# A change to a kernel

A Trainium2 kernel in raw Bass. Each change is traced through the code before it is run; then its result is given, and at the end why.

## The inputs

From the reference program:

~~~python
D_MODEL = 1024
BATCH = 1
SEQ = 512
DEPTH = 2
DEC_BATCH = 1
DEC_SEQ = 32
PAST_LEN = 128
CHUNK = 64
N_EVEN = (DEPTH + 1) // 2
N_ODD = DEPTH // 2
ALPHA = (2 * DEPTH) ** 0.25
BETA = (8 * DEPTH) ** -0.25
LN_EPS = 1e-5
D_MIX = D_MODEL
GLA_HEADS = 4
GLA_DV = D_MIX // 2 // GLA_HEADS
GLA_DK = GLA_DV // 2
GLA_GATE_RANK = 16
GLA_GATE_TAU = 16.0
POOL_GROUPS = 4
POOL_WIDTH = D_MIX // 2
POOL_CH = POOL_WIDTH // POOL_GROUPS
POOL_WINDOWS = (2, 4, 8, 16)
POOL_HIST = 15
D_IN_EVEN = 2 * GLA_HEADS * GLA_DK + 2 * GLA_HEADS * GLA_DV + GLA_GATE_RANK + POOL_WIDTH
MLA_HEADS = 8
MLA_NOPE = 64
MLA_ROPE = 32
MLA_V = 64
MLA_Q_RANK = 256
MLA_KV_RANK = 128
ROPE_THETA = 10000.0
ATTN_Q_BLOCK = 128
MLA_SCALE = (MLA_NOPE + MLA_ROPE) ** -0.5
GMLP_GROUPS = 4
GMLP_WIDTH = D_MIX - MLA_HEADS * MLA_V
GMLP_CH = GMLP_WIDTH // GMLP_GROUPS
GMLP_CHUNK = 128
D_IN_ODD = MLA_Q_RANK + MLA_KV_RANK + MLA_ROPE + 2 * GMLP_WIDTH
N_GROUPS = 4
EXPERTS_PER_GROUP = 8
TOP_K = 2
~~~

The reference program's inputs, by name, type and shape:

~~~text
x_prompt: float32 [1, 512, 1024]
x_sample: float32 [1, 32, 1024]
state_gla: float32 [1, 1, 4, 64, 128]
state_pool: float32 [1, 1, 15, 512]
cache_mla_ckv: float32 [1, 1, 128, 128]
cache_mla_kpe: float32 [1, 1, 128, 32]
w_in_even: float32 [1, 1024, 2064]
w_gate_up: float32 [1, 16, 256]
b_gate: float32 [1, 256]
gla_norm_g: float32 [1, 128]
pool_w: float32 [1, 4, 128, 128]
pool_scale: float32 [1, 512]
w_out_even: float32 [1, 1024, 1024]
w_in_odd: float32 [1, 1024, 1440]
mla_q_norm_g: float32 [1, 256]
mla_w_uq: float32 [1, 256, 768]
mla_kv_norm_g: float32 [1, 128]
mla_w_uk: float32 [1, 128, 512]
mla_w_uv: float32 [1, 128, 512]
gmlp_norm_g: float32 [1, 512]
gmlp_norm_b: float32 [1, 512]
gmlp_ws: float32 [1, 4, 128, 128]
gmlp_bs: float32 [1, 4, 128]
w_out_odd: float32 [1, 1024, 1024]
ln_mix_g: float32 [2, 1024]
ln_mix_b: float32 [2, 1024]
router_group_w: float32 [2, 1024, 4]
router_group_b: float32 [2, 4]
router_expert_w: float32 [2, 1024, 32]
router_expert_b: float32 [2, 32]
expert_w1: float32 [2, 32, 1024, 256]
expert_w3: float32 [2, 32, 1024, 256]
expert_w2: float32 [2, 32, 256, 1024]
ln_ffn_g: float32 [2, 1024]
ln_ffn_b: float32 [2, 1024]
~~~

## The kernel

This version passes the check below. Parts that the changes do not touch are left out, as marked.

~~~python
import concourse.bass as bass
from concourse import mybir
from contextlib import ExitStack
import numpy as np
F32 = mybir.dt.float32
I32 = mybir.dt.int32
U32 = mybir.dt.uint32
ALU = mybir.AluOpType
ACT = mybir.ActivationFunctionType
AX = mybir.AxisListType
P = 128
DM = 1024
KT = DM // P
SEQ, DEC, PAST = 512, 32, 128
TOK = SEQ + DEC
ROWS = [128, 128, 128, 128, 32]
NT = len(ROWS)
# ... lines 18 to 20 left out
NE, DE = 32, 256
NG, EPG = 4, 8
# ... lines 23 to 29 left out
ORDERS = [[4, 0, 1, 2, 3], [0, 1, 2, 3, 4]]
HALF = DM // 2
MH, MN, MR, MV = 8, 64, 32, 64
QW, QR = MN + MR, 256
AW, MW = QR + P + MR, 512
SCALE = float((MN + MR) ** -0.5)
GH, GK, GV, GR = 4, 64, 128, 16
# ... lines 37 to 39 left out
    table[name] = a
def constant_table():
# ... lines 42 to 51 left out
    for layer, order in enumerate(ORDERS):
# ... lines 53 to 63 left out
        before = (i[:, None] - P) > (i[None, :] - w)
# ... lines 65 to 78 left out
    at, places = 0, {}
    for g in ("all", "route", "even", "rope"):
        first = at
# ... lines 82 to 86 left out
class Constants:
    def __init__(self, nc, ctx, S, group, name):
        first, width = S.places["group " + group]
        self.places, self.tile = S.places, ctx.enter_context(nc.sbuf_tensor(name, [P, width], F32))
        self.source = S.d["constants"][:, first:first + width]
    def __call__(self, name):
        at, width = self.places[name]
        return self.tile[:, at:at + width]
class Stage(ExitStack):
# ... lines 96 to 98 left out
    def sb(self, name, shape, dt=F32):
        return self.enter_context(self.nc.sbuf_tensor(self.prefix + name, shape, dt))
    def sem(self, name):
        self.sems.append(self.nc.alloc_semaphore(self.prefix + "s_" + name))
        return self.sems[-1]
# ... lines 104 to 111 left out
        self.sem, self.n = sem, 0
# ... lines 113 to 116 left out
class Norm:
    def __init__(self, nc, sb, sem, name, ring=2, by_act=False):
# ... lines 119 to 148 left out
    def centre(self, dve, t, n, src):
        V, i = self.nc.vector, t % self.ring
        V.scalar_tensor_tensor(src[0:n, :], src[0:n, :], self.mv[0:n, i, 0:1], self.g[0:n, :], ALU.subtract, ALU.mult).then_inc(self.centred, 1)
    def finish(self, dve, t, n, src, dst):
# ... lines 153 to 155 left out
        V.scalar_tensor_tensor(dst[0:n, :], src[0:n, :], self.rstd[0:n, i:i + 1], self.b[0:n, :], ALU.mult, ALU.add).then_inc(self.done, 1)
    def scalar(self, act, t, n, src=None):
        A, i = self.nc.scalar, t % self.ring
        act.wait_ge(self.var, t + 1)
        A.activation(self.rstd[0:n, i:i + 1], self.ve[0:n, i:i + 1], ACT.Sqrt).then_inc(self.root, 1)
        if self.by_act and t < NT - 1:
            act.wait_ge(self.root, t + 1)
            A.activation(self.shift[0:n, i:i + 1], self.neg[0:n, i:i + 1], ACT.Copy, scale=self.rstd[0:n, i:i + 1]).then_inc(self.shifted, 1)
            act.wait_ge(self.shifted, t + 1)
            A.activation(src[0:n, :], src[0:n, :], ACT.Identity, bias=self.shift[0:n, i:i + 1], scale=self.rstd[0:n, i:i + 1]).then_inc(self.scaled, 1)
    def pool(self, pool, t, n, src, dst):
        G, i = self.nc.gpsimd, t % self.ring
        if t < NT - 1:
            if self.by_act:
                pool.wait_ge(self.scaled, t + 1)
                G.tensor_tensor(src[0:n, :], src[0:n, :], self.g[0:n, :], ALU.mult).then_inc(self.gained, 1)
                pool.wait_ge(self.gained, t + 1)
                G.tensor_tensor(dst[0:n, :], src[0:n, :], self.b[0:n, :], ALU.add).then_inc(self.done, 1)
# ... lines 174 to 176 left out
            G.tensor_scalar(src[0:n, :], src[0:n, :], self.rstd[0:n, i:i + 1], None, ALU.mult).then_inc(self.scaled, 1)
            pool.wait_ge(self.scaled, t + 1)
            G.tensor_tensor(dst[0:n, :], src[0:n, :], self.b[0:n, :], ALU.add).then_inc(self.done, 1)
class Weights(Stage):
# ... lines 181 to 183 left out
        self.S, self.layer, self.more = S, layer, None
# ... lines 185 to 190 left out
    def at(self, j):
# ... lines 192 to 197 left out
    def load13(self, sp, e, j):
        for i, name in enumerate(("expert_w1", "expert_w3")):
            sp.dma_start(self.w13(j)[:, i, :, :, :], self.S.d[name][self.layer, bass.ds(e, 1), :, :].rearrange("e (h p k) n -> p (e h) k n", h=2, k=4)).then_inc(self.in13[j], 16)
    def load2(self, sp, e, j):
        sp.dma_start(self.w2(j), self.S.d["expert_w2"][self.layer, bass.ds(e, 1), :, :].rearrange("e (p f) n -> p (e f) n", f=2)).then_inc(self.in2[j], 16)
    def load_first(self, sp, places):
        for m in places:
            self.load13(sp, m, m)
            self.load2(sp, m, m)
class Logits:
    FIRST = 2 * (Weights.W13 + Weights.W2)
    def __init__(self, nc, S, W, order, banks):
        self.nc, self.S, self.W, self.order, self.banks = nc, S, W, order, banks
# ... lines 211 to 221 stand in the diff
        for h in range(2):
            m = 2 * i + h
            if m >= 4:
                pe.wait_ge(self.copied, m - 3)
            for q in range(4):
# ... lines 227 to 229 left out
    def copy(self, act, i):
        n = ROWS[self.order[i]]
        for h in range(2):
# ... lines 233 to 236 left out
            self.nc.scalar.activation(self.ring[:, i % 2, 4 * h:4 * h + 4, 0:n], self.S.bank[self.banks[m % 4]][:].rearrange("p (k n) -> p k n", k=4)[:, :, 0:n],
                                      ACT.Copy).then_inc(self.copied, 1)
    def place(self, i, n):
        return self.S.bank[7 if i < NT - 1 else 6][0:n, i * 36:(i + 1) * 36]
    def product(self, pe, i):
        n = ROWS[self.order[i]]
        if i == 0:
            pe.wait_ge(self.loaded, 32)
# ... lines 245 to 251 left out
        for h, bank in enumerate((lower, upper)):
# ... lines 253 to 262 left out
    for i, (y, width) in enumerate(parts):
        cols = slice(i * width, (i + 1) * width)
        ins = V.scalar_tensor_tensor(s[0:n, cols], x_tok[0:n, t, cols], ALPHA, y, ALU.mult, ALU.add)
# ... lines 266 to 274 left out
class RowNorm:
# ... lines 276 to 291 left out
    def finish(self, dve, i, n, src, dst):
        V, r = self.nc.vector, i % self.ring
        self.link(dve, V.scalar_tensor_tensor(src[0:n, :], src[0:n, :], self.mv[0:n, r, 0:1], self.g[0:n, :], ALU.subtract, ALU.mult))
        V.scalar_tensor_tensor(dst[0:n, :], src[0:n, :], self.rstd[0:n, r:r + 1], self.b[0:n, :], ALU.mult, ALU.add).then_inc(self.done, 1)
# ... lines 296 to 298 left out
        for h, bank in enumerate((lower, upper)):
# ... lines 300 to 306 left out
def even_mixer(nc, S, W):
    bank, x_tok, ident = S.bank, S.x_tok, S.ident("ident")
# ... lines 309 to 317 left out
    R = W.logits = Logits(nc, S, W, ORDERS[0], [0, 1, 4, 5])
    with Stage(nc, "m0_") as ctx:
        sb, sem = ctx.sb, ctx.sem
        C = Constants(nc, ctx, S, "even", "m0_const")
# ... lines 322 to 350 left out
        rs, rh, rq = sb("rs", [P, GH]), sb("rh", [P, GH]), sb("rq", [P, GH])
# ... lines 352 to 358 left out
        x_in, c_in, g_in, up_in, small, ln_in = [sem(f"x_in{i}") for i in range(3)], sem("c_in"), sem("g_in"), sem("up_in"), sem("small"), sem("ln_in")
        w_in = [sem(f"w_in{c}") for c in range(4)]
        wo_in = sem("wo_in")
        p_xT, a_xT, p_g, a_g = sem("p_xT"), sem("a_xT"), sem("p_g"), sem("a_g")
        p_in, in_sb = sem("p_in"), sem("in_sb")
# ... lines 364 to 366 left out
        p_y, d_y, d_zero, d_gn, d_one = sem("p_y"), sem("d_y"), sem("d_zero"), sem("d_gn"), sem("d_one")
        dch, ach = Chain(sem("d_chain")), Chain(sem("a_chain"))
        block = ctx.enter_context(nc.Block(no_gpsimd_drain=True))
        D = S.d
        @block.sync
        def _(sp):
            sp.dma_start(S.ident.tile[:], S.ident.source).then_inc(c_in, 16)
            sp.dma_start(x_tok[:, 0:2, :], D["x_prompt"][0, 0:256, :].rearrange("(t p) d -> p t d", p=P)).then_inc(x_in[0], 16)
            sp.dma_start(x_tok[:, 2:4, :], D["x_prompt"][0, 256:512, :].rearrange("(t p) d -> p t d", p=P)).then_inc(x_in[1], 16)
            sp.dma_start(x_tok[0:DEC, 4, :], D["x_sample"][0]).then_inc(x_in[2], 16)
            win = D["w_in_even"][0].rearrange("(k p) n -> p k n", p=P)
            sp.wait_ge(d_zero, 1)
            sp.dma_start(wg[:, :, 0:GR], win[:, :, GCOL:GCOL + GR]).then_inc(g_in, 16)
            for c in range(4):
                sp.dma_start(w[c], win[:, :, COLS[c]:COLS[c] + 512]).then_inc(w_in[c], 16)
            sp.dma_start(wo[:], D["w_out_even"][0].rearrange("(k p) n -> p k n", p=P)).then_inc(wo_in, 16)
# ... lines 383 to 385 left out
            for j, dst in ((1, S.o["gla_state_sample"]), (4, S.o["gla_state_prompt"])):
                sp.wait_ge(d_st, CDONE[j + 1])
                src = state_s if j == 1 else state
# ... lines 389 to 396 left out
        def _(act):
# ... lines 398 to 433 left out
            def evacuate(j, c):
# ... lines 435 to 443 left out
                dst = (qk[0:n, j % 3, :], v[0:n, j % 3, :], r[0:n, j % 3, :], xp[0:n, j % 4, :])[c]
                src = bank[c % 2][0:n, :] if j != 1 else bank[0][DEC * c:DEC * (c + 1), :]
# ... lines 446 to 583 left out
        def _(pe):
# ... lines 585 to 670 left out
            pe.wait_ge(small, 112)
            for j, t in enumerate(ORDER):
# ... lines 673 to 675 left out
                pe.wait_ge(in_sb, 4 * j + 1)
# ... lines 677 to 695 left out
                pe.wait_ge(in_sb, 4 * j + 2)
# ... lines 697 to 707 left out
                def carried(c):
                    if j == 0 and c == 0:
                        pe.wait_ge(d_zero, 3)
# ... lines 711 to 717 left out
                pe.wait_ge(in_sb, 4 * j + 4)
# ... lines 719 to 745 left out
            for i in range(NT):
                if i < NT - 1:
                    pe.wait_ge(ln.done, PLACE[R.order[i]] + 1)
# ... lines 749 to 751 left out
def odd_mixer(nc, S, W):
    bank, x_tok, ident, D = S.bank, S.x_tok, S.ident("ident"), S.d
    KEYS = SEQ + PAST + DEC
    FIRST, FW = [0, AW, AW + MW], [AW, MW, MW]
    KPOS = [0, 128, 256, 384, SEQ + PAST]
    with Stage(nc, "m1_") as ctx:
        sb = ctx.sb
        qT = sb("qT", [P, MH, TOK])
        kT = sb("kT", [P, MH, KEYS])
        val = sb("val", [P, NT + 1, MH * MV])
        u = sb("u", [P, NT, MW])
        with Stage(nc, "m1w_") as wc, ExitStack() as inner:
            w = [S.shared[:, KT * FIRST[c]:KT * (FIRST[c] + FW[c])].rearrange("p (k n) -> p k n", k=KT) for c in range(3)]
            at = KT * (FIRST[2] + FW[2])
            xT = S.shared[:, at:at + KT * TOK].rearrange("p (k n) -> p k n", k=KT)
            w_in = [wc.sem(f"w_in{c}") for c in range(3)]
            pc = inner.enter_context(Stage(nc, "m1p_"))
            pb, sem = pc.sb, pc.sem
            C = Constants(nc, pc, S, "rope", "m1_const")
# ... lines 771 to 778 left out
            wuq = pb("wuq", [P, 2, MH * QW])
            wuk = pb("wuk", [P, MH * MN])
            wuv = pb("wuv", [P, MH * MV])
            qg = pb("qg", [P, QR])
            kg = pb("kg", [P, P])
            vg = pb("vg", [P, MW])
            vb = pb("vb", [P, MW])
            ws = pb("ws", [P, 4, P])
            wsT = pb("wsT", [P, 4, P])
            bs = pb("bs", [P, 4])
# ... lines 789 to 791 left out
            rs = pb("rs", [P, 2, 2])
            cqn = pb("cqn", [P, 2, QR])
            ckvn = pb("ckvn", [P, NT + 1, P])
            kst = pb("kst", [P, NT + 1, QW])
            rt = pb("rt", [P, 4, MR // 2])
            cqT = pb("cqT", [P, 2, P])
            ckvT = pb("ckvT", [P, KEYS])
            qr = pb("qr", [P, MH, QW])
            qt = pb("qt", [P, 4, MH, MR // 2])
            gv = pb("gv", [P, 2, MW])
# ... lines 802 to 804 left out
            vrs = pb("vrs", [P, 1])
            small, g_zero = sem("small"), sem("g_zero")
            cache_in, ws_in = sem("cache_in"), sem("ws_in")
            p_in, in_sb = sem("p_in"), sem("in_sb")
            p_ws, d_ws, a_ss, d_ss, a_rs, d_n = sem("p_ws"), sem("d_ws"), sem("a_ss"), sem("d_ss"), sem("a_rs"), sem("d_n")
# ... lines 810 to 815 stand in the diff
            def _(sp):
                win = D["w_in_odd"][0].rearrange("(k p) n -> p k n", p=P)
                def load_y(t):
                    n = ROWS[t]
                    if t >= 2:
                        sp.wait_ge(d_sum, t - 1)
                    sp.dma_start(yin[t % 2][0:n, :, :], S.y_pairs[t * P:t * P + n, :, :]).then_inc(y_in[t % 2], 16)
                def load_w(c):
                    sp.dma_start(w[c], win[:, :, FIRST[c]:FIRST[c] + FW[c]]).then_inc(w_in[c], 16)
# ... lines 825 to 829 left out
                sp.dma_start(fg[:], D["ln_ffn_g"][0:1, :].to_broadcast([P, DM])).then_inc(ln_w, 16)
                sp.dma_start(fb[:], D["ln_ffn_b"][0:1, :].to_broadcast([P, DM])).then_inc(ln_w, 16)
                for t in range(2, NT):
                    load_y(t)
                for t, n in enumerate(ROWS):
                    sp.wait_ge(d_n, t + 1)
                    sp.wait_ge(d_kpe, t + 1)
                    part = (lambda a: a[0, 0, t * P:t * P + n, :]) if t < 4 else (lambda a: a[0, 0])
                    which = "prompt" if t < 4 else "sample"
                    sp.dma_start(part(S.o["mla_ckv_" + which]), ckvn[0:n, t, :]).then_inc(S.out_done, 16)
                    sp.dma_start(part(S.o["mla_kpe_" + which]), kst[0:n, t, MN:QW]).then_inc(S.out_done, 16)
                sp.wait_ge(g_vn, NT)
                sp.dma_start(S.o["gmlp_v_sample"][0, 0], gv[0:DEC, (NT - 1) % 2, :]).then_inc(S.out_done, 16)
                sp.wait_ge(S.out_done, S.OUT_ODD)
            @block.scalar
            def _(act):
                A = nc.scalar
                def alink(ins):
# ... lines 848 to 863 stand in the diff
                    if t == 0:
                        act.wait_ge(lnT_w, 32)
                    for k in range(KT):
                        ins = A.activation(xT[:, k, t * P:t * P + n], bank[4 + k // 4][:, (k % 4) * P:(k % 4) * P + n], ACT.Identity,
                                           bias=fbT[:, k:k + 1], scale=fgT[:, k:k + 1])
                    ins.then_inc(a_z, 1)
                def evacuate(t, c):
                    n, i = ROWS[t], 3 * t + c
                    act.wait_ge(p_in, i + 1)
                    src = bank[i % 2][0:n, 0:FW[c]] if t < 4 else bank[0][DEC * c:DEC * (c + 1), 0:FW[c]]
                    if c == 0:
                        if t >= 2:
                            act.wait_ge(d_kpe, t - 1)
                            act.wait_ge(d_n, t - 1)
                        A.activation(lat[0:n, t % 2, :], src, ACT.Copy).then_inc(in_sb, 1)
                    elif c == 1:
                        A.activation(u[0:n, t, :], src, ACT.Gelu_apprx_tanh).then_inc(in_sb, 1)
                    else:
# ... lines 882 to 887 stand in the diff
                    if t >= 1:
                        act.wait_ge(d_ss, t)
                    if t >= 2:
                        act.wait_ge(d_n, t - 1)
                    alink(A.activation(sq[0:n, :], lat[0:n, t % 2, 0:QR], ACT.Square, accum_out=ss[0:n, t % 2, 0:1]))
                    A.activation(sq[0:n, 0:P], lat[0:n, t % 2, QR:QR + P], ACT.Square, accum_out=ss[0:n, t % 2, 1:2]).then_inc(a_ss, 1)
                def deviations(t):
                    n = ROWS[t]
                    act.wait_ge(d_ss, t + 1)
                    A.activation(rs[0:n, t % 2, :], ss[0:n, t % 2, :], ACT.Sqrt).then_inc(a_rs, 1)
# ... lines 898 to 903 stand in the diff
                evacuate(0, 2)
                mean_squares(0)
                for t, n in enumerate(ROWS):
                    nxt = t + 1 < NT
# ... lines 908 to 913 stand in the diff
                    A.activation(cqT[:, :, 0:n], bank[3][:, 0:256].rearrange("p (k n) -> p k n", k=2)[:, :, 0:n], ACT.Copy)
# ... lines 915 to 920 stand in the diff
                    for h in range(2):
                        ins = A.activation(qr[0:n, 4 * h:4 * h + 4, :].rearrange("p h d -> p (h d)"), bank[4 + h][0:n, 0:4 * QW], ACT.Copy)
                    ins.then_inc(a_q, 1)
# ... lines 924 to 942 stand in the diff
                def link(ins):
                    dve.wait_ge(dch.sem, dch.inc(ins))
                link(V.memset(kst[:], 0.0))
                dve.sem_inc(d_zero, 1)
                def summed(t):
                    n = ROWS[t]
                    src = x_tok[0:n, t, :]
                    dve.wait_ge(y_in[t % 2], 16 * (t // 2 + 1))
                    for k in range(2):
                        link(V.scalar_tensor_tensor(src, yin[t % 2][0:n, k, :], gates[0:n, ORDERS[0].index(t), k:k + 1], src, ALU.mult, ALU.add))
# ... lines 953 to 958 left out
                    V.tensor_scalar(src, src, fmv[0:n, 0:1], frs[0:n, :], ALU.subtract, ALU.mult).then_inc(d_z, 1)
# ... lines 960 to 967 left out
                dve.wait_ge(small, 128)
                def rotated_keys(slot, rows):
                    at = KPOS[slot] if slot < NT else SEQ
                    return V.tensor_copy(kT[MN:QW, :, at:at + rows], bank[3][MN:QW, 384:384 + rows].unsqueeze(1).to_broadcast([MR, MH, rows]))
                def statistics(t):
# ... lines 973 to 977 left out
                    dve.wait_ge(in_sb, 3 * t + 3)
# ... lines 979 to 990 left out
                for t, n in enumerate(ROWS):
# ... lines 992 to 998 left out
                    V.scalar_tensor_tensor(ckvn[0:n, t, :], lat[0:n, i, QR:QR + P], rs[0:n, i, 1:2], kg[0:n, :], ALU.mult, ALU.mult).then_inc(d_n, 1)
                    at = QR + P
# ... lines 1001 to 1007 left out
                    rotated_keys(t, n).then_inc(d_val, 1)
                    dve.wait_ge(a_q, t + 1)
                    lo, hi = qr[0:n, :, MN:MN + R2], qr[0:n, :, MN + R2:QW]
                    rotate((lo, hi), lo, hi, [qt[0:n, k, :, :] for k in range(4)], cos.unsqueeze(1).to_broadcast([n, MH, R2]),
                           sin.unsqueeze(1).to_broadcast([n, MH, R2])).then_inc(d_rope, 1)
# ... lines 1013 to 1016 left out
                    ins.then_inc(d_gated, 1)
                dve.wait_ge(p_small, NT + 1)
                V.tensor_copy(ckvT[:, SEQ:SEQ + PAST], bank[3][:, 256:384]).then_inc(d_val, 1)
                rotated_keys(NT, PAST).then_inc(d_val, 1)
                for i, (slot, rows) in enumerate([(t, P) for t in range(4)] + [(4, PAST), (5, DEC)]):
                    dve.wait_ge(p_val, i + 1)
                    V.tensor_copy(val[0:rows, slot, :], bank[4 + i % 4][0:rows, :]).then_inc(d_val, 1)
            @block.gpsimd
            def _(pool):
                G = nc.gpsimd
                G.memset(qT[QW:P, :, :], 0.0).then_inc(g_zero, 1)
                G.memset(kT[QW:P, :, :], 0.0).then_inc(g_zero, 1)
                pool.wait_ge(g_zero, 2)
                pool.wait_ge(small, 128)
                pool.wait_ge(ln_w, 32)
                def tokens(t):
# ... lines 1033 to 1036 left out
                    G.tensor_tensor(x_tok[0:n, t, :], x_tok[0:n, t, :], fb[0:n, :], ALU.add).then_inc(g_tok, 1)
                for t, n in enumerate(ROWS):
                    i = t % 2
                    pool.wait_ge(d_vs, t + 1)
                    pool.wait_ge(gch.sem, gch.inc(G.tensor_tensor(gv[0:n, i, :], gv[0:n, i, :], vg[0:n, :], ALU.mult)))
                    G.tensor_tensor(gv[0:n, i, :], gv[0:n, i, :], vb[0:n, :], ALU.add).then_inc(g_vn, 1)
# ... lines 1043 to 1046 left out
            def _(pe):
                T = nc.tensor
                def project(t, c):
                    n, i = ROWS[t], 3 * t + c
                    if t == 0:
                        pe.wait_ge(w_in[c], 16)
                    if t == 4 and c > 0:
                        return
                    if i >= 2:
                        pe.wait_ge(in_sb, i - 1)
                    if t == 4:
                        for k in range(KT):
                            for g in range(3):
                                mm = T.matmul(bank[0][DEC * g:DEC * (g + 1), 0:FW[g]], xT[:, k, t * P:t * P + n], w[g][:, k, :], start=(k == 0), stop=(k == KT - 1))
                        mm.then_inc(p_in, 3)
                        return
# ... lines 1063 to 1068 stand in the diff
                            T.transpose(bank[3][:, k * P:k * P + rows], cqn[0:rows, slot % 2, k * P:(k + 1) * P], ident[0:rows, 0:rows])
                    T.transpose(bank[3][:, 256:256 + rows], ckvn[0:rows, slot, :], ident[0:rows, 0:rows])
                    T.transpose(bank[3][0:QW, 384:384 + rows], kst[0:rows, slot, :], ident[0:rows, 0:rows]).then_inc(p_small, 1)
                def turn_z(t):
                    n = ROWS[t]
# ... lines 1074 to 1076 left out
                    elif t == 1:
# ... lines 1078 to 1087 left out
                pe.wait_ge(ws_in, 32)
                for g in range(4):
                    mm = T.transpose(bank[7][:, g * P:(g + 1) * P], ws[:, g, :], ident)
                mm.then_inc(p_ws, 1)
                pe.wait_ge(small, 128)
                for t, n in enumerate(ROWS):
                    nxt = t + 1 < NT
# ... lines 1095 to 1100 stand in the diff
                        pe.wait_ge(d_val, t)
                    small_transposes(t, n, True)
                    if nxt:
                        project(t + 1, 1)
                    pe.wait_ge(a_cqT, t + 1)
                    if t >= 1:
                        pe.wait_ge(a_q, t)
                    for h in range(2):
                        for k in range(2):
                            mm = T.matmul(bank[4 + h][0:n, 0:4 * QW], cqT[:, k, 0:n], wuq[:, k, h * 4 * QW:(h + 1) * 4 * QW], start=(k == 0), stop=(k == 1))
# ... lines 1111 to 1116 stand in the diff
                    pe.wait_ge(d_ws, 1)
                    if t >= 1:
                        pe.wait_ge(d_gated, t)
                    for g in range(4):
# ... lines 1121 to 1126 stand in the diff
                    for h in range(MH):
                        mm = T.transpose(bank[6 + h // 4][0:QW, (h % 4) * P:(h % 4) * P + n], qr[0:n, h, :], ident[0:n, 0:n])
                    mm.then_inc(p_qT, 1)
                pe.wait_ge(cache_in, 32)
                pe.wait_ge(d_val, NT)
# ... lines 1132 to 1147 stand in the diff
                        pe.wait_ge(d_val, NT + 2 + i - 3)
                    T.matmul(bank[4 + i % 4][0:rows, :], ckvT[:, at:at + rows], wuv[:], start=True, stop=True).then_inc(p_val, 1)
        with Stage(nc, "m1a_") as ac:
            ab, sem = ac.sb, ac.sem
            wo = ab("wo", [P, KT, DM])
            pr = ab("pr", [P, 3, SEQ])
# ... lines 1154 to 1166 left out
            R = W.logits = Logits(nc, S, W, ORDERS[1], [3, 4, 5, 6])
            items = [(t, h) for t in range(NT) for h in range(MH)]
            KB = [[(k, k * P, P) for k in range(t + 1)] for t in range(4)] + [[(4, SEQ, PAST), (5, SEQ + PAST, DEC)]]
# ... lines 1170 to 1173 left out
            def _(sp):
                sp.dma_start(wo[:], D["w_out_odd"][0].rearrange("(k p) n -> p k n", p=P)).then_inc(wo_in, 16)
                sp.dma_start(ln.g[:], D["ln_mix_g"][1:2, :].to_broadcast([P, DM])).then_inc(ln_in, 16)
                sp.dma_start(ln.b[:], D["ln_mix_b"][1:2, :].to_broadcast([P, DM])).then_inc(ln_in, 16)
# ... lines 1178 to 1183 left out
            def _(pe):
                T = nc.tensor
                def scores(i):
                    t, h = items[i]
                    n, first = ROWS[t], KB[t][0][1]
                    if i >= 3:
                        pe.wait_ge(a_p, i - 2)
                    T.matmul(bank[i % 3][0:n, 0:WIDTH[t]], qT[:, h, t * P:t * P + n], kT[:, h, first:first + WIDTH[t]], start=True, stop=True).then_inc(p_s, 1)
# ... lines 1192 to 1276 left out
            def _(act):
                A = nc.scalar
                def turned_u(t, source):
# ... lines 1280 to 1284 left out
                    A.activation(cat[:, 4:8, 0:n], bank[source][:].rearrange("p (k n) -> p k n", k=4)[:, :, 0:n], ACT.Copy).then_inc(a_u, 1)
                def turned_att(t, source):
# ... lines 1287 to 1289 left out
                    A.activation(cat[:, 0:4, 0:n], bank[source][:].rearrange("p (k n) -> p k n", k=4)[:, :, 0:n], ACT.Copy).then_inc(a_att, 1)
# ... lines 1291 to 1306 left out
            def _(dve):
# ... lines 1308 to 1331 left out
                def normalise(t):
# ... lines 1333 to 1338 left out
                    V.tensor_tensor(att[0:n, :, :], bank[5][0:n, :].rearrange("p (h d) -> p h d", h=MH),
                                    den[0:n, t % 2, :].unsqueeze(2).to_broadcast([n, MH, MV]), ALU.mult).then_inc(d_att, 1)
# ... lines 1341 to 1373 left out
def moe(nc, S, W):
    bank, x_tok, ident, gates = S.bank, S.x_tok, S.ident("ident"), S.gates
    layer, place, turn = W.layer, W.place, W.turn
    LAST = [place(PEELED), place(PEELED + 1)]
    LOADED = [2 * turn(PEELED + j) - PEELED for j in range(2)]
    L = f"l{layer}_"
    with Stage(nc, L) as ctx:
        sb = ctx.sb
        W.more = sb("more", [P, (NBUF - 2) * (W.W13 + W.W2)])
        meta = sb("meta", [1, 64], I32)
        need = sb("need", [1, 64], I32)
        gidx = sb("gidx", [P, MAXB + 4], I32)
        sidx = sb("sidx", [P, MAXB + 2], I32)
        xg = sb("e_xg", [P, 2, HALF])
        gcur = sb("e_gcur", [P, 2], I32)
# ... lines 1389 to 1398 stand in the diff
            gi = rb("r_gi", [P, NT, 8], U32)
            gsel = rb("r_gsel", [P, NT])
            pen = rb("r_pen", [P, NT, NG])
            em = rb("r_em", [P, NT, NE])
            ev = rb("r_ev", [P, NT, 8])
            ei = rb("r_ei", [P, NT, 8], U32)
            esel = rb("r_esel", [P, NT, 2])
            ge = rb("r_ge", [P, NT, NG])
            gp = rb("r_gp", [P, NT])
            dv = rb("r_dv", [P, NT])
# ... lines 1409 to 1419 left out
            cnt = rb("r_cnt", [NE, 1])
            cmp9 = rb("r_cmp9", [NE, 9])
            nblk = rb("r_nblk", [NE, 1])
            nblkb = rb("r_nblkb", [NE, P])
            bend = rb("r_bend", [NE, 1])
            cmpb = rb("r_cmpb", [NE, OVER])
            base = rb("r_base", [P, NE])
            row = rb("r_row", [1, 64])
# ... lines 1428 to 1434 stand in the diff
            dch = Chain(rs("d_chain"))
# ... lines 1436 to 1444 stand in the diff
                nc.gpsimd.memset(xg[:], 0.0).then_inc(xg_zero, 1)
                nc.gpsimd.memset(gcur[:], 0).then_inc(xg_zero, 1)
                pool.wait_ge(xg_zero, 2)
                pool.wait_ge(S.x_stored, 16 * NT * (layer + 1))
                pool.wait_ge(d_gather, 1)
# ... lines 1450 to 1452 left out
                        out=xg[:, j, :], out_offset=None, in_=S.x_rows,
                        in_offset=bass.IndirectOffsetOnAxis(ap=gidx[:, j:j + 1].bitcast(U32), axis=0),
                        bounds_check=bound, oob_is_err=False).then_inc(xg_in[j], 16)
            @block.tensor
            def _(pe):
# ... lines 1458 to 1464 stand in the diff
                T.matmul(bank[0][:, 0:FINAL * NE], C("tri_strict"), A[:, 0:FINAL, :].rearrange("p t e -> p (t e)"), start=True, stop=False, skip_group_check=True)
                for i in range(FINAL):
                    T.matmul(bank[0][:, (i + 1) * NE:NT * NE].rearrange("p (t e) -> p t e", e=NE), C("ones"),
                             A[:, i:i + 1, :].to_broadcast([P, NT - 1 - i, NE]), start=False, stop=False, skip_group_check=True)
                pe.wait_ge(d_top, 2)
                T.matmul(bank[1][0:NE, 0:1], A[:, FINAL, :], C("ones")[:, 0:1], start=False, stop=True).then_inc(p_count, 1)
                T.matmul(bank[0][:, FINAL * NE:NT * NE], C("tri_strict"), A[:, FINAL, :], start=False, stop=True, skip_group_check=True).then_inc(p_count, 1)
                pe.wait_ge(d_blocks, 1)
                T.matmul(bank[2][:, 0:NE], nblkb[:], C("tri_strict")[0:NE, 0:NE], start=True, stop=True).then_inc(p_base, 1)
                T.matmul(bank[3][0:NE, 0:1], C("tri_incl")[0:NE, 0:NE], nblk[:], start=True, stop=True).then_inc(p_base, 1)
# ... lines 1475 to 1480 left out
                T.matmul(bank[4][0:1, 0:OVER], C("ones")[0:NE, 0:1], cmpb[:], start=True, stop=True).then_inc(p_over, 1)
            @block.scalar
            def _(act):
# ... lines 1484 to 1488 left out
                act.wait_ge(S.x_stored, 16 * NT * (layer + 1))
                for t, n in enumerate(ROWS):
                    nc.scalar.activation(x_tok[0:n, t, :], x_tok[0:n, t, :], ACT.Copy, scale=ALPHA).then_inc(a_res, 1)
                act.wait_ge(a_res, NT)
            @block.vector
            def _(dve):
                V = nc.vector
                def link(ins):
# ... lines 1497 to 1503 stand in the diff
                    if first <= SAMPLE < last:
                        ins = V.tensor_tensor(lg[0:DEC, SAMPLE, :], R.place(SAMPLE, DEC), bias[0:DEC, :], ALU.add)
                    full = [i for i in range(first, last) if i != SAMPLE]
# ... lines 1507 to 1513 stand in the diff
                        ins = V.max(gm[:, i, :], g8[:, i, :])
                    link(ins)
                    for i in range(first, last):
                        ins = V.max_index(gi[:, i, :], gm[:, i, :], g8[:, i, :])
                    link(ins)
                    link(V.tensor_copy(gsel[:, s], gi[:, s, 0]))
                    link(V.tensor_tensor(pen[:, s, :], C("iota")[:, 0:NG].unsqueeze(1).to_broadcast([P, c, NG]),
                                         gsel[:, s].unsqueeze(2).to_broadcast([P, c, NG]), ALU.not_equal))
                    for i in range(first, last):
# ... lines 1523 to 1548 left out
                V.tensor_copy(nblkb[:], nblk[:].to_broadcast([NE, P])).then_inc(d_blocks, 1)
# ... lines 1550 to 1569 left out
                for half in range(2):
# ... lines 1571 to 1573 left out
                    V.tensor_tensor(val[:, s, :], ohb[:, s, :], C(f"assignment{layer}")[:, s].unsqueeze(2).to_broadcast([P, NT, MAXB]), ALU.mult).then_inc(d_place, 1)
                dve.wait_ge(p_base, 2)
                link(V.tensor_copy(bend[:], bank[3][0:NE, 0:1]))
                V.tensor_scalar(cmpb[:], C("iota")[0:NE, 0:OVER], bend[:], None, ALU.is_ge).then_inc(d_over, 1)
# ... lines 1578 to 1604 left out
        with Stage(nc, L) as ec:
# ... lines 1606 to 1776 left out
            def _(dve):
# ... lines 1778 to 1795 left out
                def pair(b, done):
# ... lines 1797 to 1818 left out
def combine(nc, S, layer, turned=None):
    bank, x_tok, ident, gates = S.bank, S.x_tok, S.ident("ident"), S.gates
    with Stage(nc, f"c{layer}_") as cc:
# ... lines 1822 to 1826 left out
        ln_w, summed, first, p_xT, a_xT = cs("ln_w"), cs("summed"), cs("first"), cs("p_xT"), cs("a_xT")
# ... lines 1828 to 1857 left out
        def _(dve):
            V = nc.vector
            for t, n in enumerate(ROWS):
                src = s[0:n, t, :]
# ... lines 1862 to 1888 left out
def combine_last(nc, S, layer):
    bank, x_tok, ident, gates = S.bank, S.x_tok, S.ident("ident"), S.gates
    with Stage(nc, f"c{layer}_") as cc:
# ... lines 1892 to 1903 left out
        def _(sp):
# ... lines 1905 to 1909 left out
            for t, n in enumerate(ROWS):
                sp.wait_ge(d_out, t + 1)
                dst = S.o["y_prompt"][0, t * P:t * P + n, :] if t < 4 else S.o["y_sample"][0, :, :]
# ... lines 1913 to 1981 left out
def stream_step(nc, d, o, places):
    with ExitStack() as ctx:
        S = State()
        S.d, S.o, S.places = d, o, places
        S.x_tok = ctx.enter_context(nc.sbuf_tensor("x_tok", [P, NT, DM], F32))
        S.ident = Constants(nc, ctx, S, "all", "ident")
        S.bank = [ctx.enter_context(nc.psum_tensor(f"bank{i}", [P, 512], F32)) for i in range(8)]
        S.shared = ctx.enter_context(nc.sbuf_tensor("shared", [P, max(4 * KT * 512, 2 * (Weights.W13 + Weights.W2) + KT * TOK)], F32))
        S.gates = ctx.enter_context(nc.sbuf_tensor("gates", [P, NT, 2], F32))
        S.out_done = ctx.enter_context(nc.semaphore("out_done"))
        S.x_stored = ctx.enter_context(nc.semaphore("x_stored"))
        S.out_pool = ctx.enter_context(nc.semaphore("out_pool"))
        S.x_rows = nc.dram_tensor("x_rows", [2 * TOK, HALF], F32, kind="Internal").ap()
        S.y_rows = nc.dram_tensor("y_rows", [4 * TOK, HALF], F32, kind="Internal").ap()
        S.y_pairs = S.y_rows.rearrange("(t k h) c -> t k (h c)", k=2, h=2)
        S.OUT_ODD = 16 * (4 + 2 * NT + 1)
# ... lines 1998 to 2017 left out
def kernel(**inputs):
# ... lines 2019 to 2022 left out
    table, places = constant_table()
# ... lines 2024 to 2037 left out
~~~

## The check

Each version is built for the chip and then run in the instruction-level simulator with its race detector on. The run must end, and the outputs must be finite and agree with the reference within bounds. A version can fail by a data race, a semaphore race, a deadlock, NaN or inf, wrong values, a read of memory that it has not written, or a refusal by the build. The simulator fills memory that was never written with NaN and refuses most reads of bytes that still belong to an earlier tile. The race detector takes semaphore waits and drains, with what follows from them, as order. Queue order serves between TensorE's matmuls and transposes, except in the row-tile case below; on another engine it does not order a compute instruction's write after an earlier compute instruction's read, whatever the distance. It also counts as data races, when nothing orders them, two engines on one PSUM bank and 32-partition quadrant, reads included; two matmuls from different row tiles of one tiling mode into one bank and quadrant; and two Pool instructions in which different Q7 cores both read or both write the same 16 partitions, the cores being counted from each operand's start partition. A wait on an engine's compute instruction covers its earlier compute instructions. Most reads of SBUF or PSUM bytes last written under another tensor's name are refused, padding included.

## Change 1, to the kernel above

~~~diff
--- before.py
+++ after.py
@@ -211,11 +211,21 @@
         part = S.shared[:, self.FIRST:]
         self.ring = part[:, 0:2 * KT * P].rearrange("p (i k n) -> p i k n", i=2, k=KT)
         self.wr = part[:, 2 * KT * P:2 * KT * P + KT * (NG + NE)].rearrange("p (k n) -> p k n", k=KT)
+        at = 2 * KT * P + KT * (NG + NE)
+        self.first, self.width = S.places["group route"]
+        self.bias = part[:, at:at + NG + NE]
+        self.table = part[:, at + NG + NE:at + NG + NE + self.width]
         self.loaded, self.turned, self.copied, self.ready = (W.sem("logits_" + x) for x in ("loaded", "turned", "copied", "ready"))
     def load(self, sp):
         layer = self.W.layer
         sp.dma_start(self.wr[:, :, 0:NG], self.S.d["router_group_w"][layer].rearrange("(k p) n -> p k n", p=P)).then_inc(self.loaded, 16)
         sp.dma_start(self.wr[:, :, NG:], self.S.d["router_expert_w"][layer].rearrange("(k p) n -> p k n", p=P)).then_inc(self.loaded, 16)
+        sp.dma_start(self.bias[:, 0:NG], self.S.d["router_group_b"][layer:layer + 1, :].to_broadcast([P, NG])).then_inc(self.loaded, 16)
+        sp.dma_start(self.bias[:, NG:], self.S.d["router_expert_b"][layer:layer + 1, :].to_broadcast([P, NE])).then_inc(self.loaded, 16)
+        sp.dma_start(self.table, self.S.d["constants"][:, self.first:self.first + self.width]).then_inc(self.loaded, 16)
+    def constant(self, name):
+        at, width = self.S.places[name]
+        return self.table[:, at:at + width]
     def turn(self, pe, i):
         t = self.order[i]
         n = ROWS[t]
@@ -810,6 +820,7 @@
             p_small, a_cqT, p_uq, a_q, d_rope, p_qT, a_qT = (sem(x) for x in ("p_small", "a_cqT", "p_uq", "a_q", "d_rope", "p_qT", "a_qT"))
             d_kpe, d_vv, a_vrs, d_vs, g_vn, p_gate, d_gated = (sem(x) for x in ("d_kpe", "d_vv", "a_vrs", "d_vs", "g_vn", "p_gate", "d_gated"))
             p_k, a_k, p_val, d_val, d_zero = sem("p_k"), sem("a_k"), sem("p_val"), sem("d_val"), sem("d_zero")
+            p_key, a_key = sem("p_key"), sem("a_key")
             dch, ach, gch = Chain(sem("d_chain")), Chain(sem("a_chain")), Chain(sem("g_chain"))
             block = pc.enter_context(nc.Block(no_gpsimd_drain=True))
             @block.sync
@@ -848,16 +859,6 @@
                     act.wait_ge(ach.sem, ach.inc(ins))
                 act.dma_start(fgT[:], D["ln_ffn_g"][0].rearrange("(k p) -> p k", p=P), allow_slow_non_contiguous=True).then_inc(lnT_w, 16)
                 act.dma_start(fbT[:], D["ln_ffn_b"][0].rearrange("(k p) -> p k", p=P), allow_slow_non_contiguous=True).then_inc(lnT_w, 16)
-                act.dma_start(ws[:], D["gmlp_ws"][0].rearrange("g t s -> t g s")).then_inc(ws_in, 16)
-                act.dma_start(C.tile[:], C.source).then_inc(ws_in, 16)
-                act.dma_start(ckvn[:, NT, :], D["cache_mla_ckv"][0, 0]).then_inc(cache_in, 16)
-                act.wait_ge(d_zero, 1)
-                act.dma_start(kst[:, NT, MN:QW], D["cache_mla_kpe"][0, 0]).then_inc(cache_in, 16)
-                for dst, src in ((qg, D["mla_q_norm_g"][0:1, :].to_broadcast([P, QR])), (kg, D["mla_kv_norm_g"][0:1, :].to_broadcast([P, P])),
-                                 (vg, D["gmlp_norm_g"][0:1, :].to_broadcast([P, MW])), (vb, D["gmlp_norm_b"][0:1, :].to_broadcast([P, MW])),
-                                 (wuq, D["mla_w_uq"][0].rearrange("(k p) n -> p k n", p=P)), (wuk, D["mla_w_uk"][0]), (wuv, D["mla_w_uv"][0]),
-                                 (bs, D["gmlp_bs"])):
-                    act.dma_start(dst[:], src).then_inc(small, 16)
                 def turned_z(t):
                     n = ROWS[t]
                     act.wait_ge(p_z, t + 1)
@@ -882,6 +883,11 @@
                         if t >= 2:
                             act.wait_ge(p_gate, t - 1)
                         A.activation(gv[0:n, t % 2, :], src, ACT.Gelu_apprx_tanh).then_inc(in_sb, 1)
+                def prompt_keys(pair):
+                    act.wait_ge(p_key, pair + 1)
+                    for h in range(2):
+                        ins = A.activation(kT[0:MN, 2 * pair + h, 0:SEQ], bank[(pair + 1) % 2][MN * h:MN * (h + 1), 0:SEQ], ACT.Copy)
+                    ins.then_inc(a_key, 1)
                 def mean_squares(t):
                     n = ROWS[t]
                     act.wait_ge(in_sb, 3 * t + 1)
@@ -898,6 +904,16 @@
                     act.wait_ge(d_vv, t + 1)
                     A.activation(vrs[0:n, :], vve[0:n, :], ACT.Sqrt).then_inc(a_vrs, 1)
                 turned_z(0)
+                act.dma_start(ws[:], D["gmlp_ws"][0].rearrange("g t s -> t g s")).then_inc(ws_in, 16)
+                act.dma_start(C.tile[:], C.source).then_inc(ws_in, 16)
+                act.dma_start(ckvn[:, NT, :], D["cache_mla_ckv"][0, 0]).then_inc(cache_in, 16)
+                act.wait_ge(d_zero, 1)
+                act.dma_start(kst[:, NT, MN:QW], D["cache_mla_kpe"][0, 0]).then_inc(cache_in, 16)
+                for dst, src in ((qg, D["mla_q_norm_g"][0:1, :].to_broadcast([P, QR])), (kg, D["mla_kv_norm_g"][0:1, :].to_broadcast([P, P])),
+                                 (vg, D["gmlp_norm_g"][0:1, :].to_broadcast([P, MW])), (vb, D["gmlp_norm_b"][0:1, :].to_broadcast([P, MW])),
+                                 (wuq, D["mla_w_uq"][0].rearrange("(k p) n -> p k n", p=P)), (wuk, D["mla_w_uk"][0]), (wuv, D["mla_w_uv"][0]),
+                                 (bs, D["gmlp_bs"])):
+                    act.dma_start(dst[:], src).then_inc(small, 16)
                 evacuate(0, 0)
                 turned_z(1)
                 evacuate(0, 1)
@@ -908,6 +924,8 @@
                     deviations(t)
                     if nxt:
                         evacuate(t + 1, 0)
+                    else:
+                        prompt_keys(0)
                     act.wait_ge(p_small, t + 1)
                     if t >= 1:
                         act.wait_ge(p_uq, t)
@@ -915,6 +933,8 @@
                     A.activation(ckvT[:, KPOS[t]:KPOS[t] + n], bank[3][:, 256:256 + n], ACT.Copy).then_inc(a_cqT, 1)
                     if nxt:
                         evacuate(t + 1, 1)
+                    else:
+                        prompt_keys(1)
                     act.wait_ge(p_uq, t + 1)
                     if t >= 1:
                         act.wait_ge(p_qT, t)
@@ -924,19 +944,20 @@
                     if nxt:
                         evacuate(t + 1, 2)
                         mean_squares(t + 1)
+                    else:
+                        prompt_keys(2)
                     if t + 2 < NT:
                         turned_z(t + 2)
                     act.wait_ge(p_qT, t + 1)
                     for h in range(2):
                         ins = A.activation(qT[0:QW, 4 * h:4 * h + 4, t * P:t * P + n], bank[6 + h][0:QW, :].rearrange("p (h n) -> p h n", h=4)[:, :, 0:n], ACT.Copy)
                     ins.then_inc(a_qT, 1)
-                for i in range(8):
-                    pair, part = i // 2, i % 2
-                    keys = slice(0, SEQ) if part == 0 else slice(SEQ, KEYS)
-                    width = keys.stop - keys.start
-                    act.wait_ge(p_k, i + 1)
-                    A.activation(kT[0:MN, 2 * pair, keys], bank[i % 4][0:MN, 0:width], ACT.Copy)
-                    A.activation(kT[0:MN, 2 * pair + 1, keys], bank[i % 4][MN:P, 0:width], ACT.Copy).then_inc(a_k, 1)
+                prompt_keys(3)
+                for pair in range(4):
+                    act.wait_ge(p_k, pair + 1)
+                    for h in range(2):
+                        ins = A.activation(kT[0:MN, 2 * pair + h, SEQ:KEYS], bank[pair][MN * h:MN * (h + 1), 0:KEYS - SEQ], ACT.Copy)
+                    ins.then_inc(a_k, 1)
             @block.vector
             def _(dve):
                 V = nc.vector
@@ -1063,6 +1084,14 @@
                     for k in range(KT):
                         mm = T.matmul(bank[i % 2][0:n, 0:FW[c]], xT[:, k, t * P:t * P + n], w[c][:, k, :], start=(k == 0), stop=(k == KT - 1))
                     mm.then_inc(p_in, 1)
+                def prompt_keys(pair):
+                    if pair == 0:
+                        pe.wait_ge(in_sb, 3 * (NT - 1))
+                    elif pair == 1:
+                        pe.wait_ge(in_sb, 3 * NT)
+                    else:
+                        pe.wait_ge(a_key, pair - 1)
+                    T.matmul(bank[(pair + 1) % 2][:, 0:SEQ], wuk[:, pair * P:(pair + 1) * P], ckvT[:, 0:SEQ], start=True, stop=True).then_inc(p_key, 1)
                 def small_transposes(slot, rows, latents):
                     if latents:
                         for k in range(2):
@@ -1095,6 +1124,9 @@
                     if nxt:
                         pe.wait_ge(a_z, t + 2)
                         project(t + 1, 0)
+                    else:
+                        prompt_keys(0)
+                        prompt_keys(1)
                     pe.wait_ge(d_n, t + 1)
                     pe.wait_ge(d_kpe, t + 1)
                     if t >= 1:
@@ -1111,6 +1143,8 @@
                     mm.then_inc(p_uq, 1)
                     if nxt:
                         project(t + 1, 2)
+                    else:
+                        prompt_keys(2)
                     if t + 2 < NT:
                         turn_z(t + 2)
                     pe.wait_ge(g_vn, t + 1)
@@ -1121,6 +1155,8 @@
                         mm = T.matmul(bank[2][0:n, g * P:(g + 1) * P], wsT[0:n, g, 0:n], gv[0:n, t % 2, g * P:(g + 1) * P],
                                       start=(g == 0), stop=(g == 3), skip_group_check=True)
                     mm.then_inc(p_gate, 1)
+                    if not nxt:
+                        prompt_keys(3)
                     pe.wait_ge(d_rope, t + 1)
                     if t >= 1:
                         pe.wait_ge(a_qT, t)
@@ -1132,16 +1168,11 @@
                 small_transposes(NT, PAST, False)
                 pe.wait_ge(d_val, NT + 1)
                 pe.wait_ge(in_sb, 3 * NT)
-                for i in range(8):
-                    pair, part = i // 2, i % 2
-                    keys = slice(0, SEQ) if part == 0 else slice(SEQ, KEYS)
-                    if i >= 4:
-                        pe.wait_ge(a_k, i - 3)
-                    if i == 3:
-                        pe.wait_ge(d_val, NT + 2)
-                    if i == 2:
-                        pe.wait_ge(d_gated, NT)
-                    T.matmul(bank[i % 4][:, 0:keys.stop - keys.start], wuk[:, pair * P:(pair + 1) * P], ckvT[:, keys], start=True, stop=True).then_inc(p_k, 1)
+                pe.wait_ge(d_val, NT + 2)
+                pe.wait_ge(d_gated, NT)
+                pe.wait_ge(a_key, 4)
+                for pair in range(4):
+                    T.matmul(bank[pair][:, 0:KEYS - SEQ], wuk[:, pair * P:(pair + 1) * P], ckvT[:, SEQ:KEYS], start=True, stop=True).then_inc(p_k, 1)
                 pe.wait_ge(a_qT, NT)
                 for i, (at, rows) in enumerate([(0, P), (128, P), (256, P), (384, P), (SEQ, PAST), (SEQ + PAST, DEC)]):
                     if i >= 4:
@@ -1389,10 +1420,9 @@
         xg_in = [W.sem(f"xg_in{j}") for j in range(2)]
         with Stage(nc, L) as rc:
             rb, rs = rc.sb, rc.sem
-            C = Constants(nc, rc, S, "route", L + "const")
             R = W.logits
+            C, bias = R.constant, R.bias
             SAMPLE, FINAL = R.order.index(4), NT - 1
-            bias = rb("r_b", [P, NG + NE])
             lg = rb("r_lg", [P, NT, NG + NE])
             g8 = rb("r_g8", [P, NT, 8])
             gm = rb("r_gm", [P, NT, 8])
@@ -1428,7 +1458,6 @@
             tmp1 = rb("r_tmp1", [1, 64])
             nb1 = rb("r_nb1", [1, 1])
             tok2 = rb("r_tok2", [P, MAXB], I32)
-            w_in = rs("w_in")
             d_top, p_count, d_blocks, p_base, d_over, p_over, d_place, p_place, a_ready, a_exp = (
                 rs(x) for x in ("d_top", "p_count", "d_blocks", "p_base", "d_over", "p_over", "d_place", "p_place", "a_ready", "a_exp"))
             xg_zero, a_res, d_gather = rs("xg_zero"), rs("a_res"), rs("d_gather")
@@ -1436,9 +1465,6 @@
             block = rc.enter_context(nc.Block(no_gpsimd_drain=True))
             @block.sync
             def _(sp):
-                sp.dma_start(bias[:, 0:NG], S.d["router_group_b"][layer:layer + 1, :].to_broadcast([P, NG])).then_inc(w_in, 16)
-                sp.dma_start(bias[:, NG:], S.d["router_expert_b"][layer:layer + 1, :].to_broadcast([P, NE])).then_inc(w_in, 16)
-                sp.dma_start(C.tile[:], C.source).then_inc(w_in, 16)
                 W.load_first(sp, range(2, NBUF - 1))
             @block.gpsimd
             def _(pool):
@@ -1458,7 +1484,7 @@
                 T = nc.tensor
                 R.turn(pe, FINAL)
                 R.product(pe, FINAL)
-                pe.wait_ge(w_in, 48)
+                pe.wait_ge(R.loaded, 80)
                 pe.wait_ge(d_top, 1)
                 for i in range(FINAL):
                     T.matmul(bank[1][0:NE, 0:1], A[:, i, :], C("ones")[:, 0:1], start=(i == 0), stop=False)
@@ -1497,7 +1523,7 @@
                     dve.wait_ge(dch.sem, dch.inc(ins))
                 link(V.memset(g8[:], -BIG))
                 link(V.memset(lg[:], 0.0))
-                dve.wait_ge(w_in, 48)
+                dve.wait_ge(R.loaded, 80)
                 def choose(first, last):
                     s, c = slice(first, last), last - first
                     dve.wait_ge(R.ready, last)
@@ -1507,7 +1533,7 @@
                     if full:
                         a, b = full[0], full[-1] + 1
                         ins = V.tensor_tensor(lg[:, a:b, :], bank[7 if b < NT else 6][:, a * 36:b * 36].rearrange("p (t n) -> p t n", n=36),
-                                              bias[:].unsqueeze(1).to_broadcast([P, b - a, 36]), ALU.add)
+                                              bias.unsqueeze(1).to_broadcast([P, b - a, 36]), ALU.add)
                     link(ins)
                     link(V.tensor_copy(g8[:, s, 0:NG], lg[:, s, 0:NG]))
                     for i in range(first, last):
~~~

### Trace

1. Hunks in order.
- `Logits.__init__`: views `bias` and `table` in the tail of `S.shared`, behind `ring` and `wr`.
- `Logits.load`: three more DMAs, all `.then_inc(self.loaded, 16)`. New `constant`.
- Odd mixer semaphores: `p_key`, `a_key`.
- ScalarE queue: the `ws`, constants, cache and `small` DMAs move behind `turned_z(0)`.
- ScalarE `prompt_keys(pair)`: reads banks 1,0,1,0 into `kT[0:MN, ..., 0:SEQ]`, and is placed in the last trip and after it. The old loop of 8 becomes 4 for `SEQ:KEYS`.
- TensorE `prompt_keys`: matmuls into banks 1,0,1,0, three in the last trip and one before the qr transposes. The tail is 4 matmuls into banks 0..3.
- `moe`: `C` and `bias` come from `R`; `w_in` and its three DMAs go, and the waits become `R.loaded` at 80. `bias[:]` becomes `bias`.

2. Space of the new views. `FIRST` is 2*(W13+W2). An expert's w1 and w3 take 2*1024*256/128 = 4096 floats per partition and w2 takes 2048, so `FIRST` = 12288. `shared` has max(16384, 12288+4352) = 16640, so `part` has 4352. The ring takes 2*8*128 = 2048, `wr` takes 8*36 = 288, and bias sits at 2336..2371. The table starts at 2372, with 1980 floats left. The names seen (`tri_strict`, `tri_incl`, `ones`, `iota`, `assignment`) are mostly 128 wide. The full width is in omitted lines, but nothing printed suggests more than 1980. SBUF as a whole does not grow, because two tensors are removed.

3. Do the new DMAs overwrite live weights or xT? In the even mixer w[3] spans 12288..16383, and in the odd one xT spans 11520..15871. `wr` at 14336 already lies in both spans, so `load` had to come after their last reader. A table up to 15871 stays inside the same regions. The call of `load` is in omitted lines. Bytes above 15871 would be outside xT in any case. The name stays `shared`, so the name rule is kept.

4. Count on `loaded`. `load` issues, with no wait between them: group weights (16), expert weights (32), group bias (48), expert bias (64), table (80). Waiters: `moe` TensorE and VectorE at 80, which is the full total. A third waiter is in `product`: `if i == 0: pe.wait_ge(self.loaded, 32)`. That line is outside every hunk and stays. Before the change 32 was the whole total of two DMAs. Can 32 now be met by other increments than those of the two `wr` DMAs?

5. Each of the five DMAs raises the semaphore by up to 16 separate engine completions. The Trainium skill's page "DMA: Bandwidth & Descriptors" says that completion is not FIFO per issuing engine and that, with DMAs in flight sharing one semaphore, a later one's early completions can fill an earlier one's count. The two bias loads together give 32, as does one bias load plus the table. The expert half of `wr` may then not have landed. `product(pe, 0)` multiplies with `wr` in the mixer block, well before either wait at 80 in `moe`. Does another wait order it? Lines 245 to 251 are omitted, but the wait just above is what serves the weights, and `copied` concerns only the ring. `load` itself contains no wait. So the wait at 32 out of 80 can be met by different increments, and the matmul's read of `wr` is unordered with its DMA writes.

6. Do other waits in the kernel lean on partial counts? `small` is waited at 128 for 2 + 1 + ... sources: `qg, kg, vg, vb, wuq, wuk, wuv, bs` are 8 DMAs, 128, the full total. `ws_in` 32 and `cache_in` 32 are totals. `y_in[t % 2]` at 16*(t//2+1) has its reload held behind `d_sum`. None printed takes a proper part of several DMAs in flight; the one in step 5 stands alone.

7. Moved ScalarE DMAs: can they deadlock? `turned_z(0)` needs `p_z` 1 and `lnT_w` 32, and the latter is issued first. VectorE produces `d_z` in `summed` ahead of `dve.wait_ge(small, 128)`; which calls come before it is partly omitted. TensorE waits for `ws_in` after `turn_z`, and `act.wait_ge(d_zero, 1)` is met at VectorE's start. Pool's `small` wait holds only its own later work. No cycle shows.

8. Prompt keys, pair 0 on TensorE at t=4: `in_sb` 12 means that evacuations 0..11 are done. Number 11 used bank 1, so bank 1 is free. `ckvT[:, 0:512]` was written by ScalarE for t=0..3, and `a_cqT` 4 was waited in trip 3. `wuk` is covered by `small` 128. Pair 1 in bank 0 waits for `in_sb` 15, so the three t=4 pieces have been copied; ScalarE does `evacuate(4, 2)` in trip 3, without needing a key matmul. Pair 2 in bank 1 waits for `a_key` 1; pair 3 in bank 0 waits for `a_key` 2. ScalarE reads `bank[(pair+1)%2]` after `p_key` pair+1, so the banks match.

9. Cycles in the last trip: ScalarE copies key 0, then waits for `p_small` 5. TensorE issues keys 0 and 1, then the transposes. Key 1 is copied before `p_uq` 5; key 2 is issued after the uq matmuls, and its wait for `a_key` 1 is met. Key 3 comes before the qr transposes, needing `a_key` 2, which ScalarE passes before its `p_uq` wait. ScalarE's key 3 copy follows `a_qT` 5. No cycle.

10. Tail: banks 0 and 1 wait for `a_key` 4, bank 2 for `d_gated` 5, bank 3 for `d_val` 7. The width is 160 of 512. ScalarE's `p_k` waits 1..4 match four increments. The copies into `kT` rows 0..63 do not meet VectorE's rows 64..95 or Pool's rows 96..127.

11. `moe`: bias and table are read by VectorE after 80 and by TensorE after 80. Other readers of `C` before that would be in omitted lines. The `unsqueeze` on an AP matches other uses.

12. Weighing: space, banks and the key schedule hold. The unchanged wait at 32 against five DMAs on `loaded` is the one fault, and it is met in the first layer. Its form is a wait that different increments can satisfy, which should be reported as a semaphore race; the unordered read of `wr` is its companion and makes a data race report the second choice. Since it depends on increments rather than timing, a detector should find it on any schedule.

Verdict before the run: it fails with a semaphore race (chance of passing: 6 in 100).

### Result

The version failed with a semaphore race.

~~~text
SemaphoreRace: PE (I-1530) waits for semaphore $115 w0_s_logits_loaded >= 32, which can be met by SP (I-64) (incremented it to 16), SP (I-65) (incremented it to 32) and also by SP (I-67) (incremented it to 64), SP (I-68) (incremented it to 80): on hardware the wait may pass after either.
~~~

## Trying a fix

Step 5 of the trace found this fault. `self.loaded` is w0_s_logits_loaded: PE (I-1530) waits for 32, SP (I-64) and (I-65) reach it, but (I-67) and (I-68), at 64 and 80, can fill it too. The wait in `product` must count all five DMAs.

~~~diff
--- before.py
+++ after.py
@@ -252,5 +252,5 @@
         n = ROWS[self.order[i]]
         if i == 0:
-            pe.wait_ge(self.loaded, 32)
+            pe.wait_ge(self.loaded, 80)
         pe.wait_ge(self.copied, 2 * i + 2)
         for k in range(KT):
~~~

Five DMAs of 16 give 80, so the first `product` starts only once both parts of `wr` have landed, and no other increment can stand in. The two waits at 80 in `moe` already take the total. SyncE's `load` holds no wait inside, so a new deadlock is unlikely. What remains is a fault hidden until now, in the moved constants and biases in `shared` or in the prompt keys; the printed lines show none. Chance of passing: 87 in 100.

The patched version passed the check.

The run confirms that awaiting all five DMAs removes the race, and that no other fault was hidden behind it in the simulator; the patched version was not run on a chip. The patch cures the fault but adds more order than needed: the first `product` now also waits for the biases and the table, which it does not read, so its overlap with those loads is given up. The wait did not have to count all five, as the try said: with a semaphore of their own for the three new DMAs, awaited in `moe`, 32 would have stayed the full total on `self.loaded`. The change itself stays whole.

## Why change 1 failed

The deciding rule is on the Trainium skill's page "DMA: Bandwidth & Descriptors": completion is not FIFO, and DMAs in flight that share a semaphore can fill each other's counts. Before the change only the two `wr` loads raised `self.loaded`, so 32 was the full total. With five DMAs a chip could multiply with router weights that have not landed; not run.

The trace in hindsight. The trace's forecast was right. Steps 4 and 5 decided it: 32 awaited out of 80, with nothing printed that orders the DMAs.

Step 1 is false in "three in the last trip and one before the qr transposes" for TensorE: all four `prompt_keys` calls are in trip t=4. Step 7 is false in "Pool's `small` wait holds only its own later work": TensorE waits for `g_vn`, which Pool raises after that wait. No cycle follows: nothing printed makes the `small` DMAs wait for Pool, and the patched version, with the same order, ran to its end.

Steps 2, 3 and 7 leaned on left-out lines: the table's width, the place of the even w[3], where `load` is called, and VectorE's order before its `small` wait. The patched version keeps those places and the moved key matmuls, so the simulator accepts them.

To carry over. When a change adds DMAs to a semaphore that already has waiters, find every waiter, those outside the diff included, and check that each awaits the full total of the DMAs that may be in flight together.
